# Transformer block with biased attention and a grouped mixture-of-experts feed-forward

A Trainium2 kernel in raw Bass, and a series of changes to it. Each change is traced through the code, then its result is given.

The kernel applies modulation and normalisation, attention with two kinds of heads, an output projection and a router, and then a feed-forward over 32 experts. SP streams weight units through the ring `W` of 12 slots, one semaphore `unit_in` per slot, and reuses a slot after its reader's count, which between expert turns is `unit_used`. The expert phase runs 16 turns per pass, two experts of 64 slots each. PE gathers tokens with one-hot matmuls, runs gate, up and down, and `scatter` adds `YH` and `YL` into `ACC` in PSUM banks 4 to 7, while ACT and DVE evacuate banks 0 to 3. Counting semaphores order the engines, and further passes run only while an expert has more tokens than the passes so far covered.

## The inputs

The reference program's inputs, by name, type and shape:

~~~text
x: float32 [1, 256, 1024]
c: float32 [1, 1024]
w_ada: float32 [1, 1024, 6144]
b_ada: float32 [1, 6144]
pre_mix_gain: float32 [1, 1024]
post_mix_gain: float32 [1, 1024]
pre_ffn_gain: float32 [1, 1024]
post_ffn_gain: float32 [1, 1024]
w_in: float32 [1, 1024, 3072]
lambda_q1: float32 [1, 64]
lambda_k1: float32 [1, 64]
lambda_q2: float32 [1, 64]
lambda_k2: float32 [1, 64]
diff_head_gain: float32 [1, 128]
w_out: float32 [1, 1024, 1024]
rel_bias: float32 [32, 12]
w_group: float32 [1, 1024, 4]
b_group: float32 [1, 4]
w_expert: float32 [1, 1024, 32]
b_expert: float32 [1, 32]
w_gate: float32 [1, 32, 1024, 512]
w_up: float32 [1, 32, 1024, 512]
w_down: float32 [1, 32, 512, 1024]
~~~

## The kernel

This version passes the check below. Parts that the changes do not touch are left out, as marked.

~~~python
import math
from contextlib import ExitStack
import concourse.bass as bass
from concourse import mybir
P = 128
SEQ, D = 256, 1024
TT = SEQ // P
DC = D // P
HEAD = 64
N_DIFF, N_MOBA = 4, 8
N_BIAS = N_DIFF + N_MOBA
PAIRS = N_DIFF + N_MOBA // 2
N_BUCKETS, MAX_DISTANCE = 32, 128
N_GROUPS, PER_GROUP = 4, 8
N_EXPERTS = N_GROUPS * PER_GROUP
FF = D // 2
FC = FF // P
EPS, NEG = 1e-6, -1e30
LAMBDA_INIT = 0.8 - 0.6 * math.exp(-0.3 * 0)
UW = 2048
RING = 12
AHEAD = 2
IN_FLIGHT = 3
HALF = 512
UPE = 6
UPT = 2 * UPE
SLOTS = 64
PASSES = SEQ // SLOTS
TURNS = N_EXPERTS // 2
LAST_TWO = TURNS // 2 - 1
ONEHOTS = 2 * TT + 1
HALVED = (3, 5)
SPARES = (8, 9, 10, 11)
def prologue_units():
    halves = [[("first", part, 2 * half + j) for part in (1, 0) for j in range(2)]
              + [("win", b, half) for b in range(2)] for half in range(2)]
    units = halves[0] + halves[1]
    ada2 = [("ada", a, k) for a in (1, 2) for k in range(DC)]
    between = (3, 2, 3, 8)
    for b in range(2, 6):
        units += [("win", b, 0), ("win", b, 1)]
        units += ada2[:between[b - 2]]
        ada2 = ada2[between[b - 2]:]
    return units + [("wout", u, 0) for u in (2, 3, 0, 1)]
UNITS = prologue_units()
BASE = len(UNITS)
UNIT_AT = {u: n for n, u in enumerate(UNITS)}
ADA_ORDER = [u for u in UNITS if u[0] == "ada"]
def slot_of(n):
    return n % RING
def uses_of(n):
    return n // RING + 1
def buckets():
    exact = N_BUCKETS // 2
    def bucket(d):
        if d < exact:
            return d
        return min(exact + int(math.log(d / exact) / math.log(MAX_DISTANCE / exact) * (N_BUCKETS - exact)),
                   N_BUCKETS - 1)
    out = []
    for d in range(SEQ):
        if out and out[-1][2] == bucket(d):
            out[-1][1] = d
        else:
            out.append([d, d, bucket(d)])
    return out
def build(nc, x, c, w_ada, b_ada, pre_mix_gain, post_mix_gain, pre_ffn_gain, post_ffn_gain, w_in,
# ... lines 68 to 70 left out
    ALU, ACT, AX = mybir.AluOpType, mybir.ActivationFunctionType, mybir.AxisListType
    ctx = ExitStack()
    with ctx:
        def sb(name, shape, dt=f32, at=ctx):
            return at.enter_context(nc.sbuf_tensor(name, shape, dt))
        def sem(name):
            return ctx.enter_context(nc.semaphore(name))
        W = [sb(f"W{slot}", [P, UW]) for slot in range(RING)]
        X = sb("X", [P, TT, D])
# ... lines 80 to 95 left out
        LE = N_EXPERTS + 1
        PG = sb("PG", [P, LE, 4, TT])
        posm = PG[:, :, 0, :].rearrange("p e t -> p t e")
        def gates(part):
            return PG[:, 0:N_EXPERTS, 1 + part, :].rearrange("p e t -> p t e")
# ... lines 101 to 111 left out
        S = sb("S", [P, 2, 2, 3 * P], at=early)
        PT = sb("PT", [P, 2, 3 * P], at=early)
# ... lines 114 to 119 left out
        MOD = sb("MOD", [P, 6 * D], at=early)
# ... lines 121 to 126 left out
        V = [sb(f"V{n}", [P, UW]) for n in range(len(SPARES))]
        H3 = sb("H3", [P, 3, TT, D], bf16)
        GU = sb("GU", [P, 2 * FF])
        XT = sb("XT", [P, DC, 2 * SLOTS])
        SG = sb("SG", [P, FC, 2 * SLOTS])
        HT = sb("HT", [P, FC, 2 * SLOTS])
        YH = sb("YH", [P, D], f32r)
        YL = sb("YL", [P, D], f32r)
        OH = sb("OH", [P, 2, TT, 2 * SLOTS], bf16)
        ST = sb("ST", [P, 2, SEQ], f32r)
        gcol = sb("gcol", [P, 2])
        junk = W[0][:, 0:D]
        PS = ctx.enter_context(nc.psum_tensor("PS", [P, 8, 512], f32))
        OUT = PS[:, 0:4, :].rearrange("p (t n) f -> p t (n f)", t=TT)
        ACC = PS[:, 4:8, :].rearrange("p (t n) f -> p t (n f)", t=TT)
        line_dram = nc.dram_tensor("line_dram", [N_BIAS, 3 * P], f32).ap()
        unit_in = [sem(f"unit_in{s}") for s in range(RING)]
        spare_in = {u: sem(f"spare_in{u}") for u in SPARES}
        ada_used, first_used, win_used = sem("ada_used"), sem("first_used"), sem("win_used")
        first_in = {n: sem(f"first_in{n}") for n, unit in enumerate(UNITS) if unit[0] == "first"}
        bank_zero = sem("bank_zero")
        c_mm, gain_mm, gcol_ready, scale_mm, scale_ready, shift_mm, shift_ready, hT_act, hT_dve = (
# ... lines 149 to 155 left out
        c_silu, mod_mm, mod_row = (sem(n) for n in ("c_silu", "mod_mm", "mod_row"))
        stat_sq, stat_std, stat_inv = sem("stat_sq"), sem("stat_std"), sem("stat_inv")
        h_ready, hT_mm, hT_ready = sem("h_ready"), sem("hT_mm"), sem("hT_ready")
        proj_ready, lam_sum, lam_exp, lam_ready = (sem(n) for n in ("proj_ready", "lam_sum", "lam_exp", "lam_ready"))
        score_mm, score_read, negmax, exp_ready, prob_ready = (sem(n) for n in ("score_mm", "score_read", "negmax", "exp_ready", "prob_ready"))
        pt_mm, pt_ready, pv_mm, y_ready = (sem(n) for n in ("pt_mm", "pt_ready", "pv_mm", "y_ready"))
        sq_mm, rms_ready, inv_rms, diag_ready, rms_mm, ydiff_ready = (
            sem(n) for n in ("sq_mm", "rms_ready", "inv_rms", "diag_ready", "rms_mm", "ydiff_ready"))
        out_mm, x2_ready, logit_mm, dve_step = (sem(n) for n in ("out_mm", "x2_ready", "logit_mm", "dve_step"))
        group_sub, group_exp, pair_sub, pair_exp = (sem(n) for n in ("group_sub", "group_exp", "pair_sub", "pair_exp"))
        gate_turned = sem("gate_turned")
        out_half, y_sq, y_sum, h_half = sem("out_half"), sem("y_sq"), sem("y_sum"), sem("h_half")
        first_onehot, gates_ready, pg_filled = (sem(n) for n in ("first_onehot", "gates_ready", "pg_filled"))
        routed, pos_mm, placed = (sem(n) for n in ("routed", "pos_mm", "placed"))
        unit_used = [sem("even_used"), sem("odd_used")]
        half_in = {u: [sem(f"even_half_in{u}"), sem(f"odd_half_in{u}")] for u in HALVED}
        onehot_ready, prep_mm, gather_mm, scatT_ready, xt_act, xt_dve = (
            sem(n) for n in ("onehot_ready", "prep_mm", "gather_mm", "scatT_ready", "xt_act", "xt_dve"))
        gu_read, gt_mm, silu_ready, hid_ready = (sem(n) for n in ("gu_read", "gt_mm", "silu_ready", "hid_ready"))
        zero_ready, part_ready, rest_ready, h3_ready = (
            sem(n) for n in ("zero_ready", "part_ready", "rest_ready", "h3_ready"))
        yh_ready, yl_ready, scat_mm = sem("yh_ready"), sem("yl_ready"), sem("scat_mm")
        gu_half, yh_half, yl_half = sem("gu_half"), sem("yh_half"), sem("yl_half")
        down_half = [sem("even_down_half"), sem("odd_down_half")]
        cur_ready, pass_shift, final_row, stored = sem("cur_ready"), sem("pass_shift"), sem("final_row"), sem("stored")
        final_scaled = sem("final_scaled")
        gained, warm = sem("gained"), sem("warm")
        block = ctx.enter_context(nc.Block())
        def projection_bank(b, half):
            return 4 + half if b == 1 else half
        def value_bank(g):
            return 6 + g % 2 if g < N_DIFF else 6
        def output_chunk(g):
            return g if g < N_DIFF else 4 + g
        ON_TENSOR = (2, 3, 6, 7)
        FIRST_DONE = {(1, 0): 2, (1, 1): 4, (0, 0): 8, (0, 1): 13, (1, 2): 17, (1, 3): 21, (0, 2): 25, (0, 3): 30}
        def by_twos(eng, two):
            two(0)
            with eng.Fori(1, LAST_TWO) as i:
                two(i)
            two(LAST_TWO)
        def spread_columns(v):
            return v.rearrange("p e (t o) -> p t e o", o=1).to_broadcast([P, TT, 2, SLOTS])
        def most_tokens(eng):
            eng.wait_ge(placed, 1)
            return eng.value_load(maxcnt[0:1, 0:1], min_val=0, max_val=SEQ)
        def more_passes(eng, most, one_pass, p=1):
            with eng.If(most > SLOTS * p):
                one_pass(p)
                if p + 1 < PASSES:
                    more_passes(eng, most, one_pass, p + 1)
        def all_passes(eng, one_pass):
            one_pass(0)
            more_passes(eng, most_tokens(eng), one_pass)
        def turns_before(i, odd, p):
            return i * 2 + (odd + TURNS * p)
        def units_before(i, odd, p, u):
            return i * (2 * UPE) + (UPE * odd + u + TURNS * UPE * p)
        def turn_in_pass(i, odd):
            return odd if isinstance(i, int) and i == 0 else 2
        def is_last(i, odd):
            return isinstance(i, int) and i == LAST_TWO and odd == 1
        def unit_of(u, which):
            return 2 * u + which
        def is_spare(i, odd, v, p):
            return p == 0 and isinstance(i, int) and i == 0 and odd == 0 and v in SPARES
        def unit_at(i, odd, v, p):
            return V[SPARES.index(v)] if is_spare(i, odd, v, p) else W[slot_of(BASE + v)]
        def unit_arrived(eng, i, odd, v, p):
            if is_spare(i, odd, v, p):
                eng.wait_ge(spare_in[v], 16)
                return
            fills = uses_of(BASE + v) + odd + TURNS * p - (v in SPARES)
            eng.wait_ge(unit_in[slot_of(BASE + v)], i * 32 + 16 * fills)
        def halves_arrived(eng, u, q, p):
            for which in (0, 1):
                if q == 0 and u in HALVED:
                    eng.wait_ge(half_in[u][which], 16 * (p + 1))
                elif q == (2 if u in HALVED else 0):
                    unit_arrived(eng, LAST_TWO, 1, unit_of(u, which), p)
        def both_used(eng, units):
            eng.wait_ge(unit_used[0], units)
            eng.wait_ge(unit_used[1], units)
        def unit_source(e, u):
            if u < 4:
                w = (w_gate, w_up)[u // 2]
                v = w.rearrange("l e (h p k) f -> h (l e) p (k f)", p=P, h=2)[u % 2]
            else:
                v = w_down.rearrange("l e (h p k) f -> h (l e) p (k f)", p=P, h=2)[u - 4]
            return v[bass.ds(e, 1)].rearrange("a p f -> (a p) f")
        @block.sync
        def _(sp):
            def load(n, source):
                k = source.shape[1]
                sp.dma_start(W[slot_of(n)][:].rearrange("p (k f) -> p k f", k=k), source).then_inc(unit_in[slot_of(n)], 16)
            def wait_reader(n):
                kind, a, b = UNITS[n]
                if kind == "first":
                    sp.wait_ge(first_used, FIRST_DONE[a, b])
                    if a == 1:
                        sp.wait_ge(scale_mm, b // 2 + 1)
                elif kind == "ada":
                    sp.wait_ge(ada_used, ADA_ORDER.index(UNITS[n]) + 1)
                elif kind == "win":
                    sp.wait_ge(win_used, 2 * (a + 1))
                else:
                    sp.wait_ge(out_mm, TT)
            for n, (kind, a, b) in enumerate(UNITS):
                if n >= RING:
                    wait_reader(n - RING)
                    sp.wait_ge(unit_in[slot_of(n - IN_FLIGHT)], 16 * uses_of(n - IN_FLIGHT))
                elif n >= AHEAD:
                    sp.wait_ge(unit_in[n - AHEAD], 16)
                if kind == "first":
                    at = a * D + b // 2 * HALF
                    rows = w_ada[0].rearrange("(k p) n -> p k n", p=P)[:, 4 * (b % 2):4 * (b % 2) + 4, at:at + HALF]
                    for pair, landed in ((0, first_in[n]), (1, unit_in[n])):
                        sp.dma_start(W[n][:, 2 * pair * HALF:2 * (pair + 1) * HALF].rearrange("p (k f) -> p k f", k=2),
                                     rows[:, 2 * pair:2 * pair + 2, :]).then_inc(landed, 16)
                elif kind == "ada":
                    load(n, w_ada[0, b * P:(b + 1) * P, a * UW:(a + 1) * UW].rearrange("p (k f) -> p k f", k=1))
                elif kind == "win":
                    load(n, w_in[0].rearrange("(h k p) n -> h p k n", h=2, p=P)[b][:, :, a * 512:(a + 1) * 512])
                else:
                    load(n, w_out[0].rearrange("(h k p) n -> h p k n", h=4, p=P)[a])
            def fetch(v, e, into, landed):
                sp.dma_start(into[:], unit_source(e, v // 2)).then_inc(landed, 16)
            def stream(p):
                first = TURNS * UPE * p
                for v in range(UPT):
                    if p == 0 and v in SPARES:
                        sp.wait_ge(pt_mm, PAIRS)
                        if v > SPARES[1]:
                            sp.wait_ge(pv_mm, PAIRS)
                            sp.wait_ge(gained, 2)
                        fetch(v, v % 2, V[SPARES.index(v)], spare_in[v])
                        continue
                    if p == 0:
                        wait_reader(BASE + v - RING)
                    else:
                        sp.wait_ge(unit_used[v % 2], first - UPE + v // 2 + 1)
                    fetch(v, v % 2, W[slot_of(BASE + v)], unit_in[slot_of(BASE + v)])
                if p == 0:
                    for v in SPARES:
                        wait_reader(BASE + v - RING)
                        fetch(v, 2 + v % 2, W[slot_of(BASE + v)], unit_in[slot_of(BASE + v)])
                    for v in range(UPT):
                        if v not in SPARES:
                            sp.wait_ge(unit_used[v % 2], v // 2 + 1)
                            fetch(v, 2 + v % 2, W[slot_of(BASE + v)], unit_in[slot_of(BASE + v)])
                with sp.Fori(2 if p == 0 else 1, TURNS - 1) as i:
                    for v in range(UPT):
                        sp.wait_ge(unit_used[v % 2], i * UPE + (first + v // 2 + 1 - UPE))
                        fetch(v, i * 2 + v % 2, W[slot_of(BASE + v)], unit_in[slot_of(BASE + v)])
                e, used = N_EXPERTS - 2, (TURNS - 1) * UPE + first
                for u in range(UPE):
                    halves = (slice(0, D), slice(D, 2 * D)) if u in HALVED else (slice(0, 2 * D),)
                    for cols in halves:
                        for which in (0, 1):
                            sp.wait_ge(unit_used[which], used + u + 1 - UPE)
                            slot = slot_of(BASE + unit_of(u, which))
                            sp.dma_start(W[slot][:, cols], unit_source(e + which, u)[:, cols]).then_inc(
                                unit_in[slot] if cols is halves[-1] else half_in[u][which], 16)
            stream(0)
            more_passes(sp, most_tokens(sp), stream)
            out_v = out[0].rearrange("(t p) d -> p t d", p=P)
            for part in range(2 * TT):
                t, cols = part // 2, slice(part % 2 * 512, part % 2 * 512 + 512)
                sp.wait_ge(final_row, part + 1)
                sp.dma_start(out_v[:, t, cols], Hn[:, t, cols]).then_inc(stored, 16)
            sp.wait_ge(stored, 16 * 2 * TT)
        @block.gpsimd
        def _(pool):
            def on_all(row, n):
                return bass.AP(row.tensor, row.offset, [[0, P], [1, n]])
            nc.gpsimd.memset(ones[:], 1.0).then_inc(pool_step, 1)
            nc.gpsimd.memset(epsb[:], EPS).then_inc(consts, 1)
            pool.wait_ge(pool_step, 1)
# ... lines 334 to 337 left out
            nc.gpsimd.iota(slot_no[:], pattern=[[0, 2 * TT], [1, SLOTS]], base=0, channel_multiplier=0,
                           allow_small_or_imprecise_dtypes=True).then_inc(consts, 1)
            nc.gpsimd.iota(num32[:], pattern=[[0, TT], [1, N_EXPERTS]], base=-64, channel_multiplier=0,
                           allow_small_or_imprecise_dtypes=True).then_inc(consts, 1)
            nc.gpsimd.memset(S[:, 0, 0, 0:2 * P], 0.0).then_inc(bank_zero, 1)
# ... lines 343 to 347 left out
            for lo, hi, b in spread:
                nc.gpsimd.tensor_scalar(line[:, P - 1 + lo:P + hi], ones[0:N_BIAS, 0:1].to_broadcast([N_BIAS, hi - lo + 1]),
                                        tabT[:, b:b + 1], None, ALU.mult).then_inc(table_set, 1)
            pool.wait_ge(table_set, len(spread))
            pool.dma_start(line_dram, line[:]).then_inc(line_out, 16)
            pool.wait_ge(line_out, 16)
            pool.wait_ge(unit_in[slot_of(UNIT_AT["win", 2, 1])], 16 * uses_of(UNIT_AT["win", 2, 1]))
            pool.dma_start(toe[:], bass.AP(line_dram.tensor, 0, [[1, P], [3 * P, N_BIAS], [1, SEQ]])).then_inc(toe_in, 16)
            pool.wait_ge(unit_in[slot_of(UNIT_AT["win", 5, 1])], 16 * uses_of(UNIT_AT["win", 5, 1]))
            with nc.allow_non_contiguous_dma(reason="router columns"):
                pool.dma_start(gain[:, 1, :], on_all(post_mix_gain, D)).then_inc(gain_in, 16)
                pool.dma_start(gain[:, 2, :], on_all(pre_ffn_gain, D)).then_inc(gain_in, 16)
# ... lines 360 to 383 left out
            def column(turn, buf):
                nc.gpsimd.tensor_copy(cur[:, buf, :, :], PG[:, bass.ds(turn * 2, 2), 0, :]).then_inc(cur_ready, 1)
            def prepare(turn, buf, m, n):
                pool.wait_ge(cur_ready, m)
                if not isinstance(n, int) or n:
                    pool.wait_ge(onehot_ready, n * ONEHOTS)
                if not (isinstance(turn, int) and turn == TURNS - 1):
                    column(turn + 1, 1 - buf)
                for t in range(TT):
                    for which in (0, 1):
                        nc.gpsimd.tensor_scalar(OH[:, buf, t, which * SLOTS:(which + 1) * SLOTS], slot_no[:, 0:SLOTS],
                                                cur[:, buf, which, t:t + 1], None, ALU.is_equal).then_inc(onehot_ready, 1)
                nc.gpsimd.tensor_copy(cur16[:, buf, :, :, :], PG[:, bass.ds(turn * 2, 2), 1:4, :]).then_inc(onehot_ready, 1)
            def one_pass(p):
# ... lines 398 to 403 left out
                else:
                    pool.wait_ge(pass_shift, p)
                    pool.wait_ge(prep_mm, TURNS * p)
                    pool.wait_ge(cur_ready, at)
                    column(0, 0)
# ... lines 409 to 421 left out
        def _(act):
            def broadcast(row, n):
                return bass.AP(row.tensor, row.offset, [[0, P], [1, n]])
# ... lines 425 to 438 left out
            def root_mean(n, source, squares):
                nc.scalar.activation(squares, source, ACT.Square, accum_out=st[:, n:n + 1]).then_inc(stat_sq, 1)
                act.wait_ge(stat_sq, n + 1)
                nc.scalar.activation(st[:, n:n + 1], st[:, n:n + 1], ACT.Sqrt, bias=epsb[:], scale=1.0 / D).then_inc(stat_std, 1)
# ... lines 443 to 478 left out
            def transposed(g):
                act.wait_ge(pt_mm, g + 1)
                if g:
                    act.wait_ge(pv_mm, g)
                maps = 1 if g < N_DIFF else 2
                nc.scalar.copy(PT[:, 0:maps, :], PS[:, 4:4 + maps, 0:3 * P]).then_inc(pt_ready, 1)
            def outputs(g):
                act.wait_ge(pv_mm, g + 1)
                y = PS[:, value_bank(g), 0:SEQ]
                nc.scalar.copy(qkT[:, output_chunk(g), :], y).then_inc(y_ready, 1)
                if g < N_DIFF:
                    nc.scalar.activation(sq[:, g * SEQ:(g + 1) * SEQ], y, ACT.Square).then_inc(y_ready, 1)
# ... lines 491 to 538 left out
            def h2_transposed(t):
                for g in (2 * t, 2 * t + 1):
                    act.wait_ge(hT_mm, g + 1)
                    nc.scalar.copy(hT[:, 4 * (g % 2):4 * (g % 2) + 4, t * P:(t + 1) * P],
                                   PS[:, 4 + g, :].rearrange("p (k t) -> p k t", k=4)).then_inc(hT_ready, 1)
            def first_part(t):
                act.wait_ge(h_ready, 3 + t)
                nc.scalar.copy(H3[:, 0, t, :], Hn[:, t, :]).then_inc(part_ready, 1)
            def half_square(n, source, half):
                cols = slice(half * FF, half * FF + FF)
                nc.scalar.activation(sq[:, cols], source[:, cols], ACT.Square, accum_out=st[:, 16 + n:17 + n]).then_inc(stat_sq if half else y_sq, 1)
            def half_root(n, count):
                act.wait_ge(y_sum, count)
                nc.scalar.activation(st[:, n:n + 1], st[:, n:n + 1], ACT.Sqrt, bias=epsb[:], scale=1.0 / D).then_inc(stat_std, 1)
# ... lines 553 to 581 left out
            def one_pass(p):
                if p:
                    act.wait_ge(scat_mm, TURNS * p)
                def output_high(buf, units):
                    both_used(act, units)
                    nc.scalar.mul(YH[:], PS[:, 2:4, :].rearrange("p b f -> p (b f)"),
                                  gcol[:, buf:buf + 1]).then_inc(yh_ready, 1)
                def tokens(n):
                    act.wait_ge(gather_mm, n * 2 + 1)
                    nc.scalar.copy(XT[:, 0:4, :], PS[:, 2, :].rearrange("p (k s) -> p k s", k=4)).then_inc(xt_act, 1)
                def gate_half(n):
                    both_used(act, n * UPE + 2)
                    nc.scalar.copy(GU[:, 0:FF], PS[:, 0, :]).then_inc(gu_half, 1)
                def up_half(n):
                    both_used(act, n * UPE + 4)
                    nc.scalar.copy(GU[:, FF:2 * FF], PS[:, 1, :]).then_inc(gu_read, 1)
# ... lines 598 to 604 left out
                def silu(n):
                    act.wait_ge(gate_turned, n + 1)
                    nc.scalar.activation(SG[:].rearrange("p k s -> p (k s)"), PS[:, 0, :], ACT.Silu).then_inc(silu_ready, 1)
                def slots(n, buf, used, bank=0):
                    act.wait_ge(prep_mm, n + 1)
                    if used:
# ... lines 611 to 636 left out
                if p:
                    act.wait_ge(scat_mm, end)
            most = most_tokens(act)
            one_pass(0)
            more_passes(act, most, one_pass)
            act.wait_ge(scat_mm, TURNS)
            root_mean(6, ACC[:, 0, :], junk)
            act.wait_ge(final_scaled, 1)
            root_mean(7, ACC[:, 1, :], junk)
        @block.vector
        def _(dve):
            steps = [0]
            def link(ins):
                steps[0] += 1
                ins.then_inc(dve_step, 1)
                dve.wait_ge(dve_step, steps[0])
            def ada(n):
                _, a, k = ADA_ORDER[n]
                at = UNIT_AT[ADA_ORDER[n]]
                dve.wait_ge(unit_in[slot_of(at)], 16 * uses_of(at))
                if n:
                    dve.wait_ge(ada_used, n)
# ... lines 659 to 661 left out
            first_ops = [0]
            def first(part, k, half, begin=0, end=HALF):
                at = UNIT_AT["first", part, 2 * half + k // 4]
                dve.wait_ge((unit_in if k % 4 > 1 else first_in)[at], 16)
                if first_ops[0]:
                    dve.wait_ge(first_used, first_ops[0])
# ... lines 668 to 675 left out
            def inverse(n):
                dve.wait_ge(stat_std, n + 1)
                nc.vector.reciprocal(st[:, 48 + n:49 + n], st[:, n:n + 1]).then_inc(stat_inv, 1)
# ... lines 679 to 715 left out
            def scores(g):
# ... lines 717 to 720 left out
                for t, cols, j in ((0, slice(0, P), slice(P - 1, None, -1)), (1, slice(P, 3 * P), slice(2 * P - 1, None, -1))):
                    if g < N_DIFF:
                        bias = toe[:, g:g + 1, j].to_broadcast([P, 2, cols.stop - cols.start])
                    else:
                        h = N_DIFF + 2 * (g - N_DIFF)
                        bias = toe[:, h:h + 2, j]
                    nc.vector.tensor_tensor(S[:, g % 2, :, cols], PS[:, 2:4, cols], bias, ALU.add).then_inc(score_read, 1)
                for t, cols in ((0, slice(0, P)), (1, slice(P, 3 * P))):
                    dve.wait_ge(score_read, 2 * g + 1 + t)
# ... lines 730 to 763 left out
            def scale_diff(half):
                dve.wait_ge(rms_mm, half + 1)
                yd = qkT[:, 2 * half:2 * half + 2, :].rearrange("p h t -> p (h t)")
                nc.vector.scalar_tensor_tensor(yd, yd, hgain[:], PS[:, 7, :], ALU.mult, ALU.mult).then_inc(ydiff_ready, 1)
# ... lines 768 to 781 left out
            def row_half(half):
                return slice(half * FF, half * FF + FF)
            def row_sum(n):
                dve.wait_ge(y_sq, n - 3)
                dve.wait_ge(stat_sq, n + 1)
                a = 16 + 2 * (n - 4)
                nc.vector.tensor_tensor(st[:, n:n + 1], st[:, a:a + 1], st[:, a + 1:a + 2], ALU.add).then_inc(y_sum, 1)
            def scaled_out(half):
                dve.wait_ge(stat_sq if half else y_sq, 5 if half else 1)
                cols = row_half(half)
                return nc.vector.tensor_tensor(Hn[:, 1, cols], OUT[:, 1, cols], MOD[:, 2 * D + half * FF:2 * D + half * FF + FF], ALU.mult)
# ... lines 793 to 817 left out
            def last_part(t):
                dve.wait_ge(part_ready, TT + t + 1)
                nc.vector.tensor_tensor(H3[:, 2, t, :], Hn[:, t, :], H3[:, 1, t, :], ALU.subtract).then_inc(h3_ready, 1)
            last_part(0)
            last_part(1)
            R = [rt[:, k, :, :] for k in range(10)]
            L = logits[:]
            G, E = L[:, :, 0:N_GROUPS], L[:, :, N_GROUPS:]
            g4 = lambda k: rt[:, k, :, 0:N_GROUPS]
            def spread(v, n):
                return v.rearrange("p (t o) -> p t o", o=1).to_broadcast([P, TT, n])
# ... lines 829 to 859 left out
            nc.vector.tensor_tensor(OH[:, 0, :, :].rearrange("p t (e s) -> p t e s", e=2),
                                    slot_no[:].rearrange("p (t e s) -> p t e s", t=TT, e=2),
                                    spread_columns(PG[:, 0:2, 0, :]), ALU.is_equal).then_inc(first_onehot, 1)
            nc.vector.tensor_reduce(maxcnt[:], PS[0:1, 1, 64:64 + N_EXPERTS], AX.X, ALU.max).then_inc(placed, 1)
            def gate_parts():
                dve.wait_ge(group_exp, 1)
# ... lines 866 to 882 left out
            def one_pass(p):
                if p:
                    dve.wait_ge(scat_mm, TURNS * p)
                    dve.wait_ge(onehot_ready, ONEHOTS * TURNS * p)
                    nc.vector.tensor_scalar(PG[:, :, 0, :], PG[:, :, 0, :], -float(SLOTS), None, ALU.add).then_inc(pass_shift, 1)
                def output_low(buf, done):
                    dve.wait_ge(yh_ready, done)
                    nc.vector.scalar_tensor_tensor(YL[:], PS[:, 2:4, :].rearrange("p b f -> p (b f)"), gcol[:, buf:buf + 1],
                                                   YH[:].bitcast(f32), ALU.mult, ALU.subtract).then_inc(yl_ready, 1)
# ... lines 892 to 899 left out
                def tokens(n, begun):
                    if begun:
                        both_used(dve, n * UPE - 2)
                    dve.wait_ge(gather_mm, n * 2 + 2)
                    nc.vector.tensor_copy(XT[:, 4:8, :], PS[:, 3, :].rearrange("p (k s) -> p k s", k=4)).then_inc(xt_dve, 1)
                def hidden(n):
                    dve.wait_ge(silu_ready, n + 1)
                    dve.wait_ge(gt_mm, n + 1)
                    nc.vector.tensor_tensor(HT[:].rearrange("p k s -> p (k s)"), SG[:].rearrange("p k s -> p (k s)"),
                                            PS[:, 1, :], ALU.mult).then_inc(hid_ready, 1)
# ... lines 910 to 925 left out
                if p:
                    dve.wait_ge(scat_mm, TURNS * (p + 1))
            most = most_tokens(dve)
            one_pass(0)
            more_passes(dve, most, one_pass)
            dve.wait_ge(scat_mm, TURNS)
            nc.vector.tensor_tensor(Hn[:, 1, :], ACC[:, 1, :], G2[:], ALU.mult).then_inc(final_scaled, 1)
            dve.wait_ge(stat_sq, 7)
# ... lines 934 to 943 left out
        def _(pe):
            def arrived(unit):
                at = UNIT_AT[unit]
                pe.wait_ge(unit_in[slot_of(at)], 16 * uses_of(at))
            pe.wait_ge(consts, 5)
            def sum_rows(parts, first_bank):
                for b, part in enumerate(parts):
                    last = nc.tensor.matmul(PS[:, first_bank + b, :], ones[:], part, start=True, stop=True)
                last.then_inc(mod_mm, 1)
            def mod_parts(a):
                return [MOD[:, a * D + 512 * b:a * D + 512 * b + 512] for b in range(2)]
            def column(out, rows, gate):
                pe.wait_ge(gate, 16)
                return nc.tensor.matmul(out, rows, ident[0:DC, 0:DC], start=True, stop=True)
# ... lines 958 to 966 left out
            def add_rows(out, part, k):
                return nc.tensor.matmul(out, MOD[:, part * D + k * P:part * D + (k + 1) * P], ones[:, 0:1],
                                        start=False, stop=True, skip_group_check=True)
            def scale_columns(half):
# ... lines 971 to 973 left out
                if half == 0:
                    pe.wait_ge(c_silu, 1)
                    for k in ON_TENSOR:
                        at = UNIT_AT["first", 1, k // 4]
                        pe.wait_ge(unit_in[at], 16)
                        for col in range(4):
                            nc.tensor.matmul(PS[:, 2, col:col + 1], W[at][:, k % 4 * HALF + col * P:k % 4 * HALF + (col + 1) * P], cS[:, k:k + 1],
# ... lines 981 to 995 left out
            def clear(bank):
                zero = S[:, 0, 0, 0:2 * P].bitcast(bf16)
                nc.tensor.matmul(PS[:, bank, :], zero[:, 0:P], zero, start=True, stop=True)
# ... lines 999 to 1142 left out
            last.then_inc(sq_mm, 1)
            def project_out(t, rows, begin, end):
                for k in rows:
                    arrived(("wout", k // 2, 0))
# ... lines 1147 to 1152 left out
            def values_out(g):
                pe.wait_ge(y_ready, N_DIFF + g + 1)
# ... lines 1155 to 1185 left out
            def turn_over(n, bank):
                for i in range(n):
                    nc.tensor.matmul(PS[:, bank, 0:P], ident[:], ident[:], start=True, stop=True)
# ... lines 1189 to 1211 left out
            E = N_EXPERTS
# ... lines 1213 to 1222 left out
            def one_pass(p):
                def gather(n, buf, turn):
# ... lines 1225 to 1232 left out
                    for k in range(DC):
                        first = k // 4 * FF + k % 4
                        for t in range(TT):
                            for part in range(3):
                                last = nc.tensor.matmul(PS[:, 2 + k // 4, k % 4 * P:(k % 4 + 1) * P], H3[:, part, t, first:first + FF - 3:4],
                                                        OH[:, buf, t, :], start=(t == 0 and part == 0),
                                                        stop=(t == TT - 1 and part == 2))
                        if k % 4 == 3:
                            last.then_inc(gather_mm, 1)
                def turn_over_half(up, done):
                    for k in range(FC):
                        first = up * FF + k // 2 * 2 * P + k % 2
                        last = nc.tensor.matmul(PS[:, up, k * P:(k + 1) * P], GU[:, first:first + 2 * P - 1:2], ident[:],
                                                start=True, stop=True)
                    last.then_inc(done, 1)
                def transpose_gate(n):
                    pe.wait_ge(gu_half, n + 1)
                    turn_over_half(0, gate_turned)
                def transpose_up(n):
                    pe.wait_ge(gu_read, n + 1)
                    turn_over_half(1, gt_mm)
                def prepare(n, buf, bank=0):
                    if bank == 0:
                        pe.wait_ge(silu_ready, n)
                    pe.wait_ge(onehot_ready, (n + 1) * ONEHOTS)
                    for t in range(TT):
                        nc.tensor.transpose(PS[:, bank, :].bitcast(bf16)[:, t * P:(t + 1) * P], OH[:, buf, t, :], ident16[:])
                    for t in range(TT):
                        for part in range(3):
                            last = nc.tensor.matmul(PS[:, bank, SEQ:SEQ + 2], OH[:, buf, t, :], cur16[:, buf, :, part, t],
                                                    start=(t == 0 and part == 0), stop=(t == TT - 1 and part == 2))
                    last.then_inc(prep_mm, 1)
                def scatter(n, buf):
                    for y, ready in ((YH, yh_ready), (YL, yl_ready)):
                        pe.wait_ge(ready, n + 1)
                        for t in range(TT):
                            for half in range(2):
                                last = nc.tensor.matmul(PS[:, 4 + 2 * t + half, :], ST[:, buf, t * P:(t + 1) * P],
                                                        y[:, half * 512:half * 512 + 512],
                                                        start=False, stop=True, skip_group_check=True)
                    last.then_inc(scat_mm, 1)
                def halves_of(which):
                    return slice(which * SLOTS, (which + 1) * SLOTS)
                def gate_up(n, i, odd):
                    late = not (turn_in_pass(i, odd) or p)
                    pe.wait_ge(xt_act, n + 1)
                    if not late:
                        pe.wait_ge(scatT_ready, n * 3 + 3)
                    for u in range(4):
                        if u == 1:
                            pe.wait_ge(xt_dve, n + 1)
                        if u == 2 and is_last(i, odd):
                            scatter(n - 1, 1 - odd)
                        if u == 3:
                            transpose_gate(n)
                            if late:
                                prepare(n, odd, 3)
                        for q in range(4):
                            if is_last(i, odd):
                                halves_arrived(pe, u, q, p)
                            elif q == 0:
                                for which in (0, 1):
                                    unit_arrived(pe, i, odd, unit_of(u, which), p)
                            k = 4 * (u % 2) + q
                            for which in (0, 1):
                                rows = halves_of(which)
                                last = nc.tensor.matmul(PS[rows, u // 2, :], XT[:, k, rows],
                                                        unit_at(i, odd, unit_of(u, which), p)[:, q * FF:(q + 1) * FF],
                                                        start=(k == 0), stop=(k == DC - 1))
                                if q == 3:
                                    last.then_inc(unit_used[which], 1)
                def down(n, i, odd):
                    pe.wait_ge(hid_ready, n + 1)
                    for u in (4, 5):
                        for which in (0, 1):
                            unit_arrived(pe, i, odd, unit_of(u, which), p)
                        for q in range(4):
                            k = 2 * (u - 4) + q // 2
                            for which in (0, 1):
                                rows = halves_of(which)
                                last = nc.tensor.matmul(PS[rows, 2 + q % 2, :], HT[:, k, rows],
                                                        unit_at(i, odd, unit_of(u, which), p)[:, q * FF:(q + 1) * FF],
                                                        start=(k == 0), stop=(k == FC - 1))
                                if q == 3:
                                    last.then_inc(unit_used[which], 1)
                def last_down(n):
                    pe.wait_ge(hid_ready, n + 1)
                    for u in (4, 5):
                        for q in range(4):
                            halves_arrived(pe, u, q, p)
                            k = 2 * (u - 4) + q // 2
                            for which in (0, 1):
                                rows = halves_of(which)
                                last = nc.tensor.matmul(PS[rows, 2 + q % 2, :], HT[:, k, rows],
                                                        unit_at(LAST_TWO, 1, unit_of(u, which), p)[:, q * FF:(q + 1) * FF],
                                                        start=(k == 0), stop=(k == FC - 1))
                                if q == 3:
                                    last.then_inc(unit_used[which], 1)
                                elif u == 5 and q == 2:
                                    last.then_inc(down_half[which], 1)
                def last_scatter(n):
                    for half in range(2):
                        for y, ready, part in ((YH, yh_ready, yh_half), (YL, yl_ready, yl_half)):
                            if half == 0:
                                pe.wait_ge(part, p + 1)
                            else:
                                pe.wait_ge(ready, n + 1)
                            for t in range(TT):
                                last = nc.tensor.matmul(PS[:, 4 + 2 * t + half, :], ST[:, 1, t * P:(t + 1) * P],
                                                        y[:, half * FF:(half + 1) * FF],
                                                        start=False, stop=True, skip_group_check=True)
                    last.then_inc(scat_mm, 1)
                def two(i):
                    for odd in (0, 1):
# ... lines 1347 to 1351 left out
                        if turn or p:
                            prepare(n, odd)
                        if turn == 2:
                            scatter(n - 2, odd)
                        if turn:
                            pe.wait_ge(xt_act, n + 1)
                            pe.wait_ge(xt_dve, n + 1)
                            if odd:
                                down(n - 1, i, 0)
                            else:
                                down(n - 1, i - 1, 1)
                        gate_up(n, i, odd)
                by_twos(pe, two)
                end = TURNS * (p + 1)
                transpose_up(end - 1)
                last_down(end - 1)
                last_scatter(end - 1)
            all_passes(pe, one_pass)
_INS = ["x", "c", "w_ada", "b_ada", "pre_mix_gain", "post_mix_gain", "pre_ffn_gain", "post_ffn_gain", "w_in",
        "lambda_q1", "lambda_k1", "lambda_q2", "lambda_k2", "diff_head_gain", "w_out", "rel_bias",
        "w_group", "b_group", "w_expert", "b_expert", "w_gate", "w_up", "w_down"]
_OUT = ((1, 256, 1024), "float32")
def kernel(**inputs):
    import numpy as _np
    import concourse.bacc as _bacc
    from concourse import mybir as _mybir
    from concourse.bass_utils import run_bass_kernel_spmd as _run
    nc = _bacc.Bacc("TRN2", target_bir_lowering=False, num_devices=1)
    arrays, args = {}, []
    for name in _INS:
        a = _np.ascontiguousarray(inputs[name])
        arrays[f"in_{name}_dram"] = a
        args.append(nc.dram_tensor(f"in_{name}_dram", a.shape, _mybir.dt.from_np(a.dtype), kind="ExternalInput").ap())
    args.append(nc.dram_tensor("out_0_dram", _OUT[0], _mybir.dt.from_np(_np.dtype(_OUT[1])), kind="ExternalOutput").ap())
# ... lines 1386 to 1389 left out
~~~

## The check

Each version is built for the chip and then run in the instruction-level simulator with its race detector on. The run must end, and the outputs must be finite and agree with the reference within bounds. A version can fail by a data race (a PSUM bank conflict among them), a semaphore race, a deadlock, NaN or inf, wrong values, a read of memory that it has not written, or a refusal by the build. The simulator fills memory that was never written with NaN and refuses most reads of bytes that still belong to an earlier tile.

## Change 1, to the kernel above

~~~diff
--- before.py
+++ after.py
@@ -168,7 +168,6 @@
         first_onehot, gates_ready, pg_filled = (sem(n) for n in ("first_onehot", "gates_ready", "pg_filled"))
         routed, pos_mm, placed = (sem(n) for n in ("routed", "pos_mm", "placed"))
         unit_used = [sem("even_used"), sem("odd_used")]
-        half_in = {u: [sem(f"even_half_in{u}"), sem(f"odd_half_in{u}")] for u in HALVED}
         onehot_ready, prep_mm, gather_mm, scatT_ready, xt_act, xt_dve = (
             sem(n) for n in ("onehot_ready", "prep_mm", "gather_mm", "scatT_ready", "xt_act", "xt_dve"))
         gu_read, gt_mm, silu_ready, hid_ready = (sem(n) for n in ("gu_read", "gt_mm", "silu_ready", "hid_ready"))
@@ -227,12 +226,6 @@
                 return
             fills = uses_of(BASE + v) + odd + TURNS * p - (v in SPARES)
             eng.wait_ge(unit_in[slot_of(BASE + v)], i * 32 + 16 * fills)
-        def halves_arrived(eng, u, q, p):
-            for which in (0, 1):
-                if q == 0 and u in HALVED:
-                    eng.wait_ge(half_in[u][which], 16 * (p + 1))
-                elif q == (2 if u in HALVED else 0):
-                    unit_arrived(eng, LAST_TWO, 1, unit_of(u, which), p)
         def both_used(eng, units):
             eng.wait_ge(unit_used[0], units)
             eng.wait_ge(unit_used[1], units)
@@ -303,19 +296,10 @@
                         if v not in SPARES:
                             sp.wait_ge(unit_used[v % 2], v // 2 + 1)
                             fetch(v, 2 + v % 2, W[slot_of(BASE + v)], unit_in[slot_of(BASE + v)])
-                with sp.Fori(2 if p == 0 else 1, TURNS - 1) as i:
+                with sp.Fori(2 if p == 0 else 1, TURNS) as i:
                     for v in range(UPT):
                         sp.wait_ge(unit_used[v % 2], i * UPE + (first + v // 2 + 1 - UPE))
                         fetch(v, i * 2 + v % 2, W[slot_of(BASE + v)], unit_in[slot_of(BASE + v)])
-                e, used = N_EXPERTS - 2, (TURNS - 1) * UPE + first
-                for u in range(UPE):
-                    halves = (slice(0, D), slice(D, 2 * D)) if u in HALVED else (slice(0, 2 * D),)
-                    for cols in halves:
-                        for which in (0, 1):
-                            sp.wait_ge(unit_used[which], used + u + 1 - UPE)
-                            slot = slot_of(BASE + unit_of(u, which))
-                            sp.dma_start(W[slot][:, cols], unit_source(e + which, u)[:, cols]).then_inc(
-                                unit_in[slot] if cols is halves[-1] else half_in[u][which], 16)
             stream(0)
             more_passes(sp, most_tokens(sp), stream)
             out_v = out[0].rearrange("(t p) d -> p t d", p=P)
@@ -1281,18 +1265,13 @@
                     for u in range(4):
                         if u == 1:
                             pe.wait_ge(xt_dve, n + 1)
-                        if u == 2 and is_last(i, odd):
-                            scatter(n - 1, 1 - odd)
                         if u == 3:
                             transpose_gate(n)
                             if late:
                                 prepare(n, odd, 3)
+                        for which in (0, 1):
+                            unit_arrived(pe, i, odd, unit_of(u, which), p)
                         for q in range(4):
-                            if is_last(i, odd):
-                                halves_arrived(pe, u, q, p)
-                            elif q == 0:
-                                for which in (0, 1):
-                                    unit_arrived(pe, i, odd, unit_of(u, which), p)
                             k = 4 * (u % 2) + q
                             for which in (0, 1):
                                 rows = halves_of(which)
@@ -1318,8 +1297,9 @@
                 def last_down(n):
                     pe.wait_ge(hid_ready, n + 1)
                     for u in (4, 5):
-                        for q in range(4):
-                            halves_arrived(pe, u, q, p)
+                        for which in (0, 1):
+                            unit_arrived(pe, LAST_TWO, 1, unit_of(u, which), p)
+                        for q in ((0, 1, 2, 3) if u == 4 else (0, 2, 1, 3)):
                             k = 2 * (u - 4) + q // 2
                             for which in (0, 1):
                                 rows = halves_of(which)
@@ -1364,6 +1344,7 @@
                 by_twos(pe, two)
                 end = TURNS * (p + 1)
                 transpose_up(end - 1)
+                scatter(end - 2, 0)
                 last_down(end - 1)
                 last_scatter(end - 1)
             all_passes(pe, one_pass)
~~~

The change loads the last turn's units whole through the `sp.Fori` loop, drops `half_in` and `halves_arrived`, moves `scatter(end - 2, 0)` to after `transpose_up`, and reorders `q` in `last_down`. Two things are to be checked: whether the `unit_in` counts match what `unit_arrived` awaits in the last turn, and whether nothing needed to reach the moved `scatter` waits for its `scat_mm` increment.

`BASE` is 40, so `v` 0 to 7 use slots 4 to 11 after 3 prologue fills, and `v` 8 to 11 use slots 0 to 3 after 4. Turns 0 and 1 plus 14 trips of `sp.Fori(2 if p == 0 else 1, TURNS)` add 16 fills; the spares' turn 0 goes to `V`, so they gain 15. Every slot ends at 19 fills, 304. `unit_arrived` with `i` 7 and `odd` 1 asks 224 + 16 · 5 = 304. Trip 15 waits for `unit_used` 85 to 90, turn 14's reads.

Between the old place and the new one PE needs the loads of `u` 2 and 3, which SP issues on `unit_used` alone, and `gu_half` 16 and `gu_read` 16. `gate_half` and `up_half` give the latter two after `both_used` 92 and 94, from PE's own gate and up matmuls. The call itself needs `yh_ready` and `yl_ready` 15; `output_high` waits on `both_used`, `output_low` on `yh_ready`, and turn 14's `down` is already issued. No wait printed for these asks for the increment. The call still stands before `last_down`, so `YH`, `YL` and banks 2 and 3 are read before turn 15's output exists.

In `last_down`, `q` 0 and 2 write bank 2, so `down_half` at `q == 2` still follows that bank's final matmul.

Verdict: it passes the check.

Result: the version passed the check.

## Change 2, on top of change 1

~~~diff
--- before.py
+++ after.py
@@ -29,7 +29,6 @@
 TURNS = N_EXPERTS // 2
 LAST_TWO = TURNS // 2 - 1
 ONEHOTS = 2 * TT + 1
-HALVED = (3, 5)
 SPARES = (8, 9, 10, 11)
 def prologue_units():
     halves = [[("first", part, 2 * half + j) for part in (1, 0) for j in range(2)]
@@ -1344,7 +1343,6 @@
                 by_twos(pe, two)
                 end = TURNS * (p + 1)
                 transpose_up(end - 1)
-                scatter(end - 2, 0)
                 last_down(end - 1)
                 last_scatter(end - 1)
             all_passes(pe, one_pass)
~~~

The change deletes the constant `HALVED` and the call `scatter(end - 2, 0)` between `transpose_up` and `last_down`. Two things are to be checked: whether `last_down` writes banks 2 and 3 of `PS` only after `output_low` has read the preceding turn's output there, and whether `scat_mm` reaches every count that its waiters ask for with every turn's `YH` and `YL` added to `ACC`.

The deleted call waited for `yl_ready` 15 ahead of `last_down`. Of the waits left there, `pe.wait_ge(hid_ready, n + 1)`, 16, is raised by `hidden` on DVE. In the kernel as printed, which passes, PE waits for `yl_ready` 15 at `u == 2`, before `transpose_up` gives that `hidden` its `gt_mm` 16. DVE's queue is in order, so turn 14's `output_low` stands ahead of turn 15's `hidden`. `hid_ready` 16 therefore covers the read of banks 2 and 3.

`scatter(n - 2, odd)` runs in turns 2 to 15: 14 calls, each adding 1 to `scat_mm`. `last_scatter` adds 1, making 15. ACT and DVE both stand at `wait_ge(scat_mm, TURNS)`, 16, and only PE raises that semaphore; PE has issued its last call of the pass. Were a second pass taken, `act.wait_ge(scat_mm, TURNS * p)` would ask for the same 16, while PE's next `scatter` needs `yh_ready` 17 from that blocked ACT.

Turn 14's experts 28 and 29 also never reach `ACC`, but values are compared only after a run that ends. `HALVED` had no use left.

Verdict: it deadlocks.

Result: the version deadlocked.

~~~text
DeadlockException: Deadlock detected!
simulate(): machine quiescent with 13 timeline(s) still parked — deadlock:
  The program has branches, so an instruction said to be still to come may never run.
  Core 0: DVE is stuck at I-2821 (TensorTensor, kernel.py:915): scat_mm (Sem221) is 15 and must be >= 16. PE I-4667 (Matmult, kernel.py:1253) would have added 1, but PE has gone past it and it hasn't run.
  Core 0: ACT is stuck at I-1974 (Activation, kernel.py:423): scat_mm (Sem221) is 15 and must be >= 16. PE I-4667 (Matmult, kernel.py:1253) would have added 1, but PE has gone past it and it hasn't run.
  Core 0: PE is stuck at I-7088 (EventSemaphore, just after kernel.py:1320): barrier_Pool_Activation_PE_DVE_SP_release (Sem97) is 0 and must be >= 1. PL I-7095 (EventSemaphore) would add 4, but c
~~~

## Change 3, to the kernel above

~~~diff
--- before.py
+++ after.py
@@ -1287,12 +1287,9 @@
                             transpose_gate(n)
                             if late:
                                 prepare(n, odd, 3)
+                        for which in (0, 1):
+                            unit_arrived(pe, i, odd, unit_of(u, which), p)
                         for q in range(4):
-                            if is_last(i, odd):
-                                halves_arrived(pe, u, q, p)
-                            elif q == 0:
-                                for which in (0, 1):
-                                    unit_arrived(pe, i, odd, unit_of(u, which), p)
                             k = 4 * (u % 2) + q
                             for which in (0, 1):
                                 rows = halves_of(which)
~~~

The change makes `gate_up` call `unit_arrived` for both units before the `q` loop in every turn, in place of `halves_arrived` in the last one. Two things are to be checked: whether the `unit_in` count awaited in the last turn is the one its loads produce, and whether columns `0:D` of the units with `u == 3` have landed in `W` before the matmuls read them.

Units `u` 0 to 3 are `v` 0 to 7, in slots 4 to 11. Each slot gets 3 prologue fills, turns 0 and 1, 13 trips for turns 2 to 14, and one increment in the last turn: 19 · 16 = 304. `unit_arrived` asks 7 · 32 + 16 · (4 + 1) = 304. For `u` 3 the last increment comes from the second half. SP issues both halves once `unit_used` reaches 88, turn 14's reads, so waiting for it at `q` 0 closes no circle.

Columns `0:D` of `u` 3 raise `half_in[3]`, which `gate_up` no longer reads. SP issues them before `D:2D` of the same slot, on the same queue. Source and destination of both DMAs have 128 rows as the slowest dimension, so by the Trainium skill's DMA page each spreads over all 16 engines. That page also states that a semaphore increment is a strongly ordered write, landing only after every earlier write of its engine.

The second half's full 16 therefore includes one increment from each engine, behind that engine's share of the first half. At 304 the whole unit is in `W`. `last_down` keeps `halves_arrived` for `u` 5.

Verdict: it passes the check.

Result: the version passed the check.
